# A change to a kernel

A Trainium2 kernel in raw Bass. Each change is traced through the code before it is run; then its result is given, and at the end why.

## The inputs

From the reference program:

~~~python
D_MODEL = 1024
BATCH = 1
SEQ = 128
DEPTH = 2
DEC_BATCH = 1
DEC_SEQ = 128
PAST_LEN = 128
GRID_W = 64
MIX_WIDTH = D_MODEL
HEAD_DIM = 64
ATT_WIDTH = MIX_WIDTH // 2
N_ATT_HEADS = ATT_WIDTH // HEAD_DIM
N_KV_HEADS = N_ATT_HEADS // 4
ML_WIDTH = MIX_WIDTH - ATT_WIDTH
N_ML_HEADS = 4
ML_HEAD_DIM = ML_WIDTH // N_ML_HEADS
MLSTM_CHUNK = 64
Q_BLOCK = 128
ROPE_BASE = 10000.0
N_EXPERTS = 16
N_EXPERT_GROUPS = 4
EXPERTS_PER_GROUP = N_EXPERTS // N_EXPERT_GROUPS
TOP_K = 2
D_EXPERT = 512
EPS = 1e-6
IN_WIDTHS = (ATT_WIDTH, N_KV_HEADS * HEAD_DIM, N_KV_HEADS * HEAD_DIM,
             ML_WIDTH, ML_WIDTH, ML_WIDTH, ML_WIDTH, 2 * N_ML_HEADS, 2 * N_ML_HEADS)
D_IN = sum(IN_WIDTHS)
kernel_name = 'hybrid_mlstm_gqa_grouped_moe_diffusion_step'
_drawn_inputs = setup_inputs
def setup_inputs(seed: int = 0) -> dict:
    key = jax.random.key(seed)
    ks = jax.random.split(key, 26)
    nrm = lambda k, shape, s=1.0: jax.random.normal(k, shape, jnp.float32) * s
    L = DEPTH
    return {
        'x_prompt': nrm(ks[0], (BATCH, SEQ, D_MODEL)),
        'x_sample': nrm(ks[1], (DEC_BATCH, DEC_SEQ, D_MODEL)),
        'c': nrm(ks[2], (DEC_BATCH, D_MODEL)),
        'cache_k': nrm(ks[3], (DEC_BATCH, L, PAST_LEN, N_KV_HEADS, HEAD_DIM)),
        'cache_v': nrm(ks[4], (DEC_BATCH, L, PAST_LEN, N_KV_HEADS, HEAD_DIM)),
        'state_C': nrm(ks[5], (DEC_BATCH, L, 2, N_ML_HEADS, ML_HEAD_DIM, ML_HEAD_DIM), 0.3),
        'state_n': nrm(ks[6], (DEC_BATCH, L, 2, N_ML_HEADS, ML_HEAD_DIM), 0.3),
        'state_m': nrm(ks[7], (DEC_BATCH, L, 2, N_ML_HEADS), 0.5),
        'c_ctx': nrm(ks[8], (D_MODEL,)),
        'w_mod': nrm(ks[9], (L, D_MODEL, 6 * D_MODEL), 0.5 * D_MODEL ** -0.5),
        'b_mod': nrm(ks[10], (L, 6 * D_MODEL), 0.02),
        'g_mix': 1.0 + nrm(ks[11], (L, D_MODEL), 0.1),
        'g_ffn': 1.0 + nrm(ks[12], (L, D_MODEL), 0.1),
        'w_in': nrm(ks[13], (L, D_MODEL, D_IN), D_MODEL ** -0.5),
        'b_igate': nrm(ks[14], (L, 2, N_ML_HEADS), 0.1),
        'b_fgate': jnp.linspace(3.0, 6.0, N_ML_HEADS, dtype=jnp.float32) + nrm(ks[15], (L, 2, N_ML_HEADS), 0.1),
        'g_q': 1.0 + nrm(ks[16], (L, HEAD_DIM), 0.1),
        'g_k': 1.0 + nrm(ks[17], (L, HEAD_DIM), 0.1),
        'g_mh': 1.0 + nrm(ks[18], (L, ML_WIDTH), 0.1),
        'w_out': nrm(ks[19], (L, MIX_WIDTH, D_MODEL), MIX_WIDTH ** -0.5),
        'w_router': nrm(ks[20], (D_MODEL, N_EXPERTS), D_MODEL ** -0.5),
        'b_router': nrm(ks[21], (N_EXPERTS,), 0.01),
        'w_e_gate': nrm(ks[22], (L, N_EXPERTS, D_MODEL, D_EXPERT), D_MODEL ** -0.5),
        'w_e_up': nrm(ks[23], (L, N_EXPERTS, D_MODEL, D_EXPERT), D_MODEL ** -0.5),
        'w_e_down': nrm(ks[24], (L, N_EXPERTS, D_EXPERT, D_MODEL), D_EXPERT ** -0.5),
    }
def setup_inputs(seed=0):
    import zlib
    import numpy as np
    out = dict(_drawn_inputs(seed))
    spreads = {}
    factors = {'g_q': 5.595, 'state_m': 2.681}
    for name, (base, spread) in spreads.items():
        noise = np.random.default_rng([zlib.crc32(name.encode()), seed]).standard_normal(out[name].shape)
        drawn = base * np.exp(spread * noise) if base else spread * noise
        out[name] = __import__('jax').numpy.asarray(drawn.astype(out[name].dtype))
    for name, factor in factors.items():
        out[name] = (out[name] * factor).astype(out[name].dtype)
    return out
~~~

## The kernel

This version passes the check below. Parts that the changes do not touch are left out, as marked.

~~~python
from collections import deque
from contextlib import ExitStack
import numpy as np
import concourse.bass as bass
from concourse import mybir
F32 = mybir.dt.float32
I32 = mybir.dt.int32
BF16 = mybir.dt.bfloat16
ALU = mybir.AluOpType
ACT = mybir.ActivationFunctionType
AX_X = mybir.AxisListType.X
P = 128
D = 1024
KD = D // P
DEPTH = 2
NB = 2
TOK = NB * P
GRID_W = 64
HD = 64
NQ = 8
NKV = 2
MH = 4
MD = 128
ML = MH * MD
E = 16
GROUPS = 4
F = 512
KF = F // P
EPS = 1e-6
ROPE_BASE = 10000.0
SLOTS = 32
PLACES = NB * SLOTS
PAIRS = E // 2
QUADS = E // 4
QW4 = 4 * SLOTS
MOD = 6 * D
MODC = MOD // P
QW = (NQ + NKV) * HD
# ... lines 39 to 47 left out
C_ID, C_KEEP, C_COS, C_SIN, C_IOTA, C_TIE, C_SELG, C_SELR, C_END = (
# ... lines 49 to 59 left out
    half = HD // 2
    freqs = (np.float32(ROPE_BASE) ** (-np.arange(0, half, 2, dtype=np.float32) / np.float32(half)))
    row = (t // GRID_W).astype(np.float32)[:, None] * freqs[None, :]
# ... lines 63 to 74 left out
SECTION_CHUNKS = {(l, s): (16 * s, 16) for l in range(DEPTH) for s in range(3)}
# ... lines 76 to 82 left out
def last_section(l):
    return later_sections(l)[-1]
# ... lines 85 to 87 left out
LATE = KD * P
# ... lines 89 to 93 left out
def bank_plan():
# ... lines 95 to 97 left out
    def put(key, bank, signalled=True):
        plan[key] = (bank, uses[bank], fulls[bank])
        uses[bank] += 1
        fulls[bank] += signalled
# ... lines 102 to 108 left out
    for l in range(DEPTH):
# ... lines 110 to 137 left out
        at = [0]
# ... lines 139 to 162 left out
            put((("logits", b), l), 4 + b)
# ... lines 164 to 175 stand in the diff
            if pair % 2 == 1 and pair < PAIRS - 1:
                for i in range(4):
                    put((("gather", pair // 2 + 1, i), l), i % 2)
# ... lines 179 to 188 stand in the diff
def weight_plan():
# ... lines 190 to 192 left out
    def put(key):
        slot = order.popleft()
        plan[key] = (slot, uses.get(slot, 0), last.get(slot))
        uses[slot] = uses.get(slot, 0) + 1
        last[slot] = key
        order.append(slot)
# ... lines 199 to 224 left out
def build(nc, t):
    banks, weights = bank_plan(), weight_plan()
    with ExitStack() as ctx:
        def sem(name):
            return ctx.enter_context(nc.semaphore(name))
        def sb(name, shape, dt=F32, where=ctx):
            return where.enter_context(nc.sbuf_tensor(name, shape, dt))
        ps = [ctx.enter_context(nc.psum_tensor(f"ps{i}", [P, 512], F32)) for i in range(8)]
# ... lines 233 to 236 left out
        xT = sb("xT", [P, KD, TOK])
        cT = sb("cT", [P, KD * NB + 30])
        cols = sb("cols", [P, DEPTH, ROWS_L])
        modc = sb("modc", [P, 2, MODC, NB])
# ... lines 241 to 247 left out
        C0 = sb("C0", [P, 2 * MH, MD + 1])
# ... lines 249 to 261 left out
        zeros = sb("zeros", [P, 1], BF16)
        count_i = sb("count_i", [P, DEPTH], I32)
        hT = sb("hT", [P, KD, TOK])
        ident = cst[:, C_ID:C_ID + P]
# ... lines 266 to 292 left out
        on = qkr[:, :, 0:NQ * HD]
        inter_s = hT.ap().rearrange("p k t -> p (k t)")[:, MH * TOK:MH * TOK + 6 * (MD + 1)].rearrange("p (n d e) -> p n d e", n=3, d=2)
        with ExitStack() as experts:
# ... lines 296 to 299 left out
            ye = sb("ye", [P, NB, D], where=experts)
# ... lines 301 to 310 left out
        gpick = lists[:, 4:8, :].rearrange("p k t -> p (k t)").rearrange("p (q b c) -> p q b c", q=QUADS, b=NB)
        hidT = ex[:, :].rearrange("p (k c) -> p k c", k=KF)
        scat = lists[:, 4:8, :]
        early = ye[:, :, :].rearrange("p b d -> p (b d)")
        awr = early[:, 0:(KD * NB + 1) * E]
        lr = early[:, 512:512 + TOK]
# ... lines 317 to 326 stand in the diff
        conde = prob[:, 1280:1280 + NB * KD].rearrange("p (b k) -> p b k", b=NB)
        bank_full = [sem(f"bank_full{i}") for i in range(8)]
        bank_read = [sem(f"bank_read{i}") for i in range(8)]
        slot_landed = [sem(f"slot_landed{i}") for i in range(OVER + 1)]
        mod_read = sem("mod_read")
        dve_step, act_step = sem("dve_step"), sem("act_step")
        const_in, x_in, cond_in, rows_in, small_in = (sem(n) for n in (
            "const_in", "x_in", "cond_in", "rows_in", "small_in"))
        gate_in = sem("gate_in")
        layer_in, state_out = sem("layer_in"), sem("state_out")
# ... lines 337 to 347 stand in the diff
                "spill_turn", "spill_landed", "spill_pick", "spill_gathered", "spill_in", "spill_hidden", "spill_exp",
                "spill_silu", "spill_act", "spill_turned", "spill_cols", "spill_down", "spill_back"))
        y_out, kv_out, m0_clear, eps_set = sem("y_out"), sem("kv_out"), sem("m0_clear"), sem("eps_set")
        first_read, last_half = sem("first_read"), sem("last_half")
        front_in = [sem(f"{g}_front_in") for g in HALVED]
        sum_step, late_step = sem("sum_step"), sem("late_step")
        def full(eng, key):
            bank, _, n = banks[key]
            eng.wait_ge(bank_full[bank], n + 1)
            return ps[bank]
        def taken(eng, *keys):
            for key in keys:
                bank, n, _ = banks[key]
                eng.wait_ge(bank_read[bank], n + 1)
        def free(key):
            return bank_read[banks[key][0]]
        def mod_row(l, s):
            n = section_slots(l, s)
            return ring[:, weights["mod", l, s, n - 1][0], 0:n * P]
# ... lines 367 to 381 left out
        def slot_space(slot):
# ... lines 383 to 392 stand in the diff
            return slot_space(SPILL_SLOTS[k])
# ... lines 394 to 403 left out
        def _(sp):
# ... lines 405 to 415 left out
            def was_read(key):
                if key[0] == "mod":
                    _, ml, ms, i = key
# ... lines 419 to 421 left out
                    if ms == 1 and i < section_slots(ml, ms) - 1:
                        sp.wait_ge(sum_step, sum_steps(ml) + 2 * NB * (i + 1))
                    elif ms == 3 and i < section_slots(ml, ms) - 1:
                        pass
                    elif i < section_slots(ml, ms) - 1:
                        sp.wait_ge(mod_read, section_reads(ml, ms, i + 1))
                    else:
                        full(sp, ("modcol", ml, ms))
                elif key[0] == "out":
                    full(sp, (("mix", 2 * key[2] + 1), key[1]))
                elif key[0] == "expert":
                    expert_read(*key[1:])
                else:
                    full(sp, ((key[0], 1), key[1]))
            def load_section(l, s, *which):
                first, chunks = SECTION_CHUNKS[l, s]
# ... lines 438 to 471 left out
            for l in range(DEPTH):
# ... lines 473 to 509 left out
                with sp.If(largest(sp, l) > SLOTS):
# ... lines 511 to 514 left out
                    with sp.Fori(0, E) as e:
                        sp.wait_ge(spill_turn[l], SPILLS * e + 1)
                        for k, w in enumerate((w_gate, w_up, w_down)):
# ... lines 518 to 528 stand in the diff
            def begin(key):
                bank, n, _ = banks[key]
                if n > 0:
                    pe.wait_ge(bank_read[bank], n)
                return ps[bank]
            def done(key, ins):
                ins.then_inc(bank_full[banks[key][0]], 1)
# ... lines 536 to 543 left out
            def late_rows(l, s):
                bank = begin(("modrow", l, s)) if s == 3 else ps[banks["modrow", l, s][0]]
                pe.wait_ge(late_step, NB * KD * (l + (s == 3)))
                for b in range(NB):
                    for g in range(4):
                        mm = pe.matmul(bank[32 * g:32 * g + 32, 0:LATE // 4], latelone[:, 31 - b:63 - b],
                                       latesum[b][:, g * LATE // 4:(g + 1) * LATE // 4], start=(s == 3 and b == 0), stop=(b == NB - 1),
                                       skip_group_check=s != 3)
                if s == 3:
                    done(("modrow", l, s), mm)
            def rows_past_late(l, s, *ks):
# ... lines 555 to 557 left out
                if 0 in ks:
                    pe.matmul(bank[:, :], zeros[:, :].broadcast_to([P, P]), zeros[:, :].broadcast_to([P, 512]), start=True, stop=False,
                              skip_group_check=True)
# ... lines 561 to 599 left out
            def section_columns(l, s):
                taken(pe, ("modrow", l, s))
                bank = begin(("modcol", l, s))
                for j in range(section_slots(l, s)):
                    mm = pe.transpose(bank[:, j * P:(j + 1) * P], mod_row(l, s)[:, j * P:(j + 1) * P], ident)
                done(("modcol", l, s), mm)
# ... lines 606 to 632 left out
            def warm(key, n, width=512):
                begin(key)
                for _ in range(n):
                    pe.matmul(ps[banks[key][0]][:, 0:width], zeros[:, :].broadcast_to([P, P]), zeros[:, :].broadcast_to([P, width]), start=True, stop=True)
# ... lines 637 to 677 left out
            for l in range(DEPTH):
# ... lines 679 to 942 left out
                fill = last_section(l)
                for i in range(4):
# ... lines 945 to 958 left out
                    if i == 2 and l + 1 < DEPTH:
                        rows_past_late(*fill, *FILLER[0])
                pe.wait_ge(part_ready, l + 1)
# ... lines 962 to 967 stand in the diff
                pe.wait_ge(sdot_ready, l + 1)
# ... lines 969 to 972 left out
                for b in range(NB):
                    taken(pe, (("logits", b), l))
                    mm = pe.matmul(bank[:, b * E:(b + 1) * E], lr[:, b * P:(b + 1) * P], cst[:, C_SELR:C_SELR + E],
                                   start=False, stop=(b == NB - 1), skip_group_check=True)
                done(("router", l), mm)
# ... lines 978 to 984 stand in the diff
                    if b == 1:
                        pe.wait_ge(h_p, HP_STEPS * l + (4, 6)[half])
                    if i != 2:
                        pe.wait_ge(h_a, HA_STEPS * l + 8 + (4, 8, None, 10)[i])
                    turned_rows = bank[:, :].rearrange("p (k q) -> p q k", k=KD)
                    for k in range(4):
                        mm = pe.transpose(turned_rows[:, 16 * k:16 * k + 16, :], h2[:, 4 * half + k, b * P:(b + 1) * P],
                                          ident.rearrange("p (q k) -> p q k", k=KD))
                    done((("tok", i), l), mm)
# ... lines 994 to 1002 left out
# ... lines 1003 to 1011 stand in the diff
# ... lines 1012 to 1040 left out
                def down(p):
                    w = [landed(("expert", l, p, 4 + j)).rearrange("p (k n) -> p k n", k=KF) for j in range(2)]
                    taken(pe, (("turn", p), l))
                    for part in range(2 if p == PAIRS - 1 else 1):
# ... lines 1045 to 1047 left out
                        for half in range(2):
                            key = (("down", p, half), l)
# ... lines 1050 to 1056 stand in the diff
                            if ks[-1] == KF - 1:
                                done(key, mm)
                def sums(b, dj):
                    return ps[4 + 2 * b + dj // 4][:, (dj % 4) * P:(dj % 4 + 1) * P]
# ... lines 1061 to 1067 left out
                def scatter_pair(p, lo, hi):
                    for dj in range(lo, hi):
                        if dj % 4 == 0:
                            taken(pe, (("down", p, dj // 4), l))
                        for b in range(NB):
                            r = slice(PLACES * b, PLACES * b + PLACES)
                            mm = pe.matmul(sums(b, dj), ye[r, p % 2, dj * P:(dj + 1) * P], scat[r, p // 2, p % 2 * P:(p % 2 + 1) * P],
# ... lines 1075 to 1080 stand in the diff
                        bank = begin((("scat", q), l))
# ... lines 1082 to 1090 left out
                def clear_sums():
                    for i in range(4):
                        taken(pe, (("scat", i), l))
                        begin((("y", i), l))
                        pe.matmul(ps[4 + i][:, :], zeros[:, :].broadcast_to([P, P]), zeros[:, :].broadcast_to([P, 512]), start=True, stop=False,
                                  skip_group_check=True)
                limit = []
                def pair(p):
                    q = p // 2
# ... lines 1100 to 1107 stand in the diff
                        scatter_quad(q - 1, 0, 4)
# ... lines 1109 to 1122 stand in the diff
                taken(pe, *[(("tok", i), l) for i in range(4)])
# ... lines 1124 to 1130 left out
                def spill(e, c):
                    n = SPILLS * e + c + 1
                    pe.wait_ge(spill_pick[l], n)
                    for k in range(KD):
                        for b in range(NB):
# ... lines 1136 to 1142 stand in the diff
                    for u in range(2):
# ... lines 1144 to 1153 left out
                    pe.wait_ge(spill_cols[l], n)
# ... lines 1155 to 1183 stand in the diff
            act.preload_act_table_set("natural_log_exp_and_others")
            for l in range(DEPTH):
                act.dma_start(rowsin[0:MODC, l, :], t["b_mod"][l].rearrange("(k c) -> k c", c=P)).then_inc(rows_in, 16)
# ... lines 1187 to 1192 left out
            for r in range(4):
                b, half = r // 2, r % 2
# ... lines 1195 to 1231 left out
            for l in range(DEPTH):
# ... lines 1233 to 1369 left out
                for h in range(MH):
                    ins = act.activation(cat[:, MH + h, 0:P], bank[:, h * P:(h + 1) * P], ACT.Copy,
                                         scale=cols[:, l, A_GMH + h:A_GMH + h + 1])
# ... lines 1373 to 1399 left out
                def pick_out(q, *which):
                    for i in which:
                        key = (("gather", q, i), l)
                        bank = full(act, key)
                        act.activation(xe[:, 2 * i:2 * i + 2, :].rearrange("p k (e b s) -> p b (k e) s", e=4, b=NB),
                                       bank[:, :].rearrange("p (b n s) -> p b n s", b=NB, n=8), ACT.Copy).then_inc(free(key), 1)
                def pair(p):
                    q, a = p // 2, p % 2
# ... lines 1408 to 1418 stand in the diff
                    bank = full(act, key)
# ... lines 1420 to 1430 stand in the diff
                    if p == 1:
                        count = largest(act, l)
                with act.If(count > SLOTS):
# ... lines 1434 to 1452 stand in the diff
            dve.memset(ones[:, :], 1.0).then_inc(ones_set, 1)
            dve.memset(zeros[:, :], 0.0).then_inc(ones_set, 1)
# ... lines 1455 to 1469 left out
            def modulation_columns(l, s):
                key = ("modcol", l, s)
                bank = full(dve, key)
                first, chunks = SECTION_CHUNKS[l, s]
                parts = 2 if (l, s) == last_section(0) else 1
                n = section_slots(l, s) // parts
                for part in range(parts):
                    span = slice(first + part * chunks // parts, first + (part + 1) * chunks // parts)
                    ins = dve.tensor_tensor(modc[:, l % 2, span, :].rearrange("p (g j) b -> p g j b", g=4),
                                            bank[:, part * n * P:(part + 1) * n * P].rearrange("p (j g r) -> p g j r", j=n, g=4)[:, :, :, 0:NB],
                                            per_col(cols[:, l, span].rearrange("p (g j) -> p g j", g=4), NB), ALU.add)
                ins.then_inc(free(key), 1)
                taken(dve, key)
                if s in (0, 2):
                    which, scale, g = (0, KD, A_GMIX) if s == 0 else (1, 4 * KD, A_GFFN)
                    dve.scalar_tensor_tensor(amp[:, l % 2, which, :, :], modc[:, l % 2, scale:scale + KD, :], 1.0,
                                             per_col(cols[:, l, g:g + KD], NB), ALU.add, ALU.mult).then_inc(mod_ready, 1)
# ... lines 1487 to 1531 left out
            def residual(l, name, gate, which=range(4)):
                for i in which:
                    key = ((name, i), l)
                    bank = full(dve, key)
                    for j in range(2):
                        for b in range(NB):
                            x = xT[:, 2 * i + j, b * P:(b + 1) * P]
                            c = j * TOK + b * P
                            ins = dve.scalar_tensor_tensor(x, bank[:, c:c + P], modc[:, l % 2, gate * KD + 2 * i + j, b:b + 1],
# ... lines 1541 to 1547 stand in the diff
                        dj, c = 4 * (i % 2) + j, i // 2
                        x = xT[:, dj, c * P:(c + 1) * P]
                        ins = dve.scalar_tensor_tensor(x, bank[:, j * P:(j + 1) * P], modc[:, l % 2, 5 * KD + dj, c:c + 1], x,
                                                       ALU.mult, ALU.add)
                    ins.then_inc(free(key), 1)
            for l in range(DEPTH):
# ... lines 1554 to 1845 left out
                step(dve.tensor_tensor(r(R_W), r(R_E), r(R_MASK), ALU.mult))
# ... lines 1847 to 1853 stand in the diff
                dve.tensor_copy(count_i[:, l:l + 1], r(R_X, 8, 9)).then_inc(free(key), 1)
                def pair(p):
                    n = 3 * PAIRS * l
                    dve.wait_ge(silu_exp, p + (PAIRS * l + 1))
# ... lines 1858 to 1860 left out
                    dve.wait_ge(silu_step, 3 * p + (n + 2))
                    dve.tensor_tensor(ex[:, :], full(dve, (("gate", p), l))[:, :], ex[:, :], ALU.mult).then_inc(silu_step, 1)
                    dve.wait_ge(silu_step, 3 * p + (n + 3))
                    dve.sem_inc(free((("gate", p), l)), 1)
# ... lines 1865 to 1880 stand in the diff
                        count = largest(dve, l)
                def spill(e, c):
# ... lines 1883 to 1890 left out
                    dve.wait_ge(spill_silu[l], m + 1)
                    for b in range(NB):
                        one = rt[:, R_G, bass.ds(e + b * E, 1)].broadcast_to([P, SLOTS])
                        ins = dve.tensor_tensor(sgate[:, b, :], spick[:, b, :], one, ALU.mult)
# ... lines 1895 to 1901 stand in the diff
                    dve.wait_ge(spill_silu[l], m + 3)
                    dve.reciprocal(some, some).then_inc(spill_silu[l], 1)
                    dve.wait_ge(spill_silu[l], m + 4)
                    dve.tensor_tensor(some, ps[2][0:PLACES, :], some, ALU.mult).then_inc(spill_silu[l], 1)
                    dve.wait_ge(spill_silu[l], m + 5)
                    dve.tensor_tensor(hid[0:PLACES, :, :].rearrange("p k q -> p q k"), ps[3][0:PLACES, :].rearrange("p (q k) -> p q k", k=KF),
                                      some.rearrange("p (q k) -> p q k", k=KF), ALU.mult).then_inc(spill_act[l], 1)
# ... lines 1909 to 1928 stand in the diff
                pool.dma_start(C0[:, :, 0:MD], t["state_C"][0, l].rearrange("a h d e -> d (a h) e")).then_inc(layer_in, 16)
# ... lines 1930 to 1955 left out
            for l in range(DEPTH):
# ... lines 1957 to 1976 left out
                taken(pool, (("C", MH - 1), l))
# ... lines 1978 to 1983 stand in the diff
                for k in range(6):
                    pool.tensor_scalar(h2[:, k, P:2 * P], sq2[:, k, P:2 * P], amp[:, l % 2, 1, k, 1:2],
                                       modc[:, l % 2, 3 * KD + k, 1:2], ALU.mult, ALU.add).then_inc(h_p, 1)
# ... lines 1987 to 1994 left out
                for h in range(2):
                    one = pick[:, 1, :, :].rearrange("p (q h e) c -> p q h e c", h=2, e=2)[:, :, 1 - h]
                    g = rt[:, R_G, E:2 * E].rearrange("p (q h e) -> p q h e", h=2, e=2)[:, :, 1 - h]
                    ins = pool.tensor_tensor(gpick[:, :, 1, h * PLACES:(h + 1) * PLACES].rearrange("p q (e c) -> p q e c", e=2),
                                             one, per_col(g, SLOTS), ALU.mult)
                ins.then_inc(gpick_ready, 1)
# ... lines 2001 to 2009 stand in the diff
        "b_router", "w_e_gate", "w_e_up", "w_e_down"]
_OUTS = [("y_prompt", (1, P, D)), ("y_sample", (1, P, D)), ("new_cache_k", (1, DEPTH, P, NKV, HD)),
# ... lines 2012 to 2027 left out
~~~

## The check

Each version is built for the chip and then run in the instruction-level simulator with its race detector on. The run must end, and the outputs must be finite and agree with the reference within bounds. A version can fail by a data race, a semaphore race, a deadlock, NaN or inf, wrong values, a read of memory that it has not written, or a refusal by the build. The simulator fills memory that was never written with NaN and refuses most reads of bytes that still belong to an earlier tile.

## Change 1, to the kernel above

~~~diff
--- before.py
+++ after.py
@@ -164,12 +164,17 @@
         turn("router")
         for i in range(4):
             turn(("tok", i))
+        if l + 1 == DEPTH:
+            put((("y", 0), l), 4)
+            put((("y", 1), l), 5)
         put(("pos", l), 6)
-        put(("count", l), 5)
+        if l + 1 == DEPTH:
+            put(("gt2", l), 6)
+        put(("count", l), 5 + l)
         for i, bank in enumerate((0, 3, 1, 2)):
             put((("gather", 0, i), l), bank)
-        for i in range(4):
-            put((("scat", i), l), 4 + i)
+        for i in range(4 if l + 1 < DEPTH else 2):
+            put((("scat", i), l), 4 + i + 2 * l)
         for pair in range(PAIRS):
             put((("gate", pair), l), 1)
             put((("up", pair), l), 2)
@@ -179,10 +184,8 @@
             put((("turn", pair), l), 3)
             put((("down", pair, 0), l), 3)
             put((("down", pair, 1), l), 2)
-        for i in range(4):
+        for i in range(4) if l + 1 < DEPTH else (2, 3):
             put((("y", i), l), 4 + i)
-    for r in range(4):
-        put(("out", r), r)
     return plan
 PROJ = {"mk": (1280, 512), "mq": (768, 512), "mv": (1792, 512), "aq": (0, 512), "akv": (512, 256),
         "mo": (2304, 512)}
@@ -317,10 +320,10 @@
         cmpa = early[:, 768:768 + P].rearrange("p (n i j) -> p n i j", i=4, j=4)
         late = lists[:, 0:4, :].rearrange("p k t -> p (k t)")
         spick, sgate = (late[:, c:c + PLACES].rearrange("p (b c) -> p b c", b=NB) for c in (0, PLACES))
-        sscat = late[0:PLACES, 128:128 + P]
+        sscat = late[:, 128:128 + P]
         shid = late[:, 384:384 + KF * PLACES].rearrange("p (k c) -> p k c", k=KF)
         xtok = ring[:, RING - 1, 0:NB * D].rearrange("p (b d) -> p b d", b=NB)
-        gated = hT[:, :, 0:P]
+        gt2 = C0[:, :, :].rearrange("p g e -> p (g e)")[:, 0:D]
         otok = sq2[:, :, :].rearrange("p k t -> p (k t)").rearrange("p (b d) -> p b d", b=NB)
         rowsin = prob[0:ROWS_L, 0:DEPTH * P].rearrange("p (l c) -> p l c", l=DEPTH)
         condr = prob[:, 1024:1024 + NB * KD].rearrange("p (b k) -> p b k", b=NB)
@@ -337,11 +340,11 @@
         names = ("ones_set cond_exp cond_silu mod_ready square_a square_v xr_ready h_a h_v h_p gate_plus awr_ready sdot_ready log1p scan_diff scan_exp "
                  "decay_exp decay_ready qk_sq qk_ssq qk_rstd qk_ready score_max kw_ready "
                  "head_rstd ml_ready head_sum part_ready c0_ready logit_max logit_exp mask_ready pick_ready gates_ready "
-                 "gpick_ready silu_exp silu_step gated_ready").split()
+                 "gpick_ready silu_exp silu_step gt2_bias").split()
         (ones_set, cond_exp, cond_silu, mod_ready, square_a, square_v, xr_ready, h_a, h_v, h_p, gate_plus, awr_ready, sdot_ready, log1p, scan_diff, scan_exp,
          decay_exp, decay_ready, qk_sq, qk_ssq, qk_rstd, qk_ready, score_max, kw_ready,
          head_rstd, ml_ready, head_sum, part_ready, c0_ready, logit_max, logit_exp, mask_ready, pick_ready, gates_ready,
-         gpick_ready, silu_exp, silu_step, gated_ready) = (sem(n) for n in names)
+         gpick_ready, silu_exp, silu_step, gt2_bias) = (sem(n) for n in names)
         (spill_turn, spill_landed, spill_pick, spill_gathered, spill_in, spill_hidden, spill_exp, spill_silu,
          spill_act, spill_turned, spill_cols, spill_down, spill_back) = (
             [sem(f"{n}{l}") for l in range(DEPTH)] for n in (
@@ -383,10 +386,13 @@
             if slot < RING:
                 return ring[:, slot, :]
             return over[:, :] if slot == OVER else beside[:, slot - RING, :]
-        def turned(p):
-            return p % 2 if p < PAIRS - 2 else 0
-        def out_rows(p):
-            if p < PAIRS - 2:
+        def turned(l, p):
+            return p % 2 if l + 1 < DEPTH and p < PAIRS - 2 else 0
+        def spilled(l, b):
+            first = (SLOTS if l + 1 < DEPTH else PLACES) * b
+            return slice(first, first + SLOTS)
+        def out_rows(l, p):
+            if l + 1 < DEPTH and p < PAIRS - 2:
                 return (slice(0, 64), p % 2), (slice(64, P), 1 - p % 2)
             return ((slice(0, P), p % 2),)
         def spill_weights(k):
@@ -518,11 +524,10 @@
                             sp.dma_start(spill_weights(k).rearrange("p (k n) -> p k n", k=(KD, KD, KF)[k]),
                                          w[l, e]).then_inc(spill_landed[l], 16)
                     sp.wait_ge(spill_turn[l], SPILLS * E + 1)
-            for b, name in enumerate(("y_prompt", "y_sample")):
-                for half in range(2):
-                    taken(sp, ("out", 2 * b + half))
-                    c = slice(half * 512, half * 512 + 512)
-                    sp.dma_start(t[name][0][:, c], otok[:, b, c]).then_inc(y_out, 16)
+            for b, half in ((0, 0), (1, 0), (1, 1)):
+                taken(sp, (("y", 2 * b + half), DEPTH - 1))
+                c = slice(half * 512, half * 512 + 512)
+                sp.dma_start(t[("y_prompt", "y_sample")[b]][0][:, c], otok[:, b, c]).then_inc(y_out, 16)
             sp.wait_ge(y_out, 16 * 2 * NB)
         @block.tensor
         def _(pe):
@@ -962,6 +967,25 @@
                 norm_sums(("ssq2", l), sq2, squares_before(l, 1), (0,), True, False)
                 raw_logits(l, 3)
                 norm_sums(("ssq2", l), sq2, squares_before(l, 1), (6, 7), False, True)
+                def own_rows(b):
+                    for half in range(2):
+                        bank = begin((("y", 2 * b + half), l))
+                        pe.matmul(bank[:, :], zeros[:, :].broadcast_to([P, P]), zeros[:, :].broadcast_to([P, 512]), start=True, stop=False,
+                                  skip_group_check=True)
+                        for k in range(4):
+                            pe.matmul(bank[:, k * P:(k + 1) * P], xT[:, 4 * half + k, b * P:(b + 1) * P], ident, start=False, stop=False,
+                                      skip_group_check=True)
+                def gate_over_places():
+                    taken(pe, ("modrow", l, 3))
+                    for half, key in enumerate((("modcol", l, 3), ("gt2", l))):
+                        bank = begin(key)
+                        for g in range(2 * half, 2 * half + 2):
+                            q, c = slice(32 * g, 32 * g + 32), (g - 2 * half) * LATE // 4
+                            for b in range(NB):
+                                mm = pe.matmul(bank[PLACES * b:PLACES * b + PLACES, c:c + LATE // 4],
+                                               ident[q, 32 * g + b:32 * g + b + 1].broadcast_to([32, PLACES]),
+                                               mod_row(l, 3)[q, 0:LATE // 4], start=True, stop=True)
+                        done(key, mm)
                 bank = begin(("router", l))
                 pe.matmul(bank[:, 0:2 * E], zeros[:, :].broadcast_to([P, P]), zeros[:, :].broadcast_to([P, 2 * E]), start=True, stop=False,
                           skip_group_check=True)
@@ -978,7 +1002,7 @@
                 if l + 1 < DEPTH:
                     rows_past_late(*fill, *FILLER[1])
                 else:
-                    warm((("tok", 0), l), 9)
+                    own_rows(0)
                 def token_rows(i):
                     b, half = i // 2, i % 2
                     bank = begin((("tok", i), l))
@@ -1003,9 +1027,13 @@
                 pe.matmul(bank[:, 0:E], keep[:, 0, :], m[0], start=True, stop=True)
                 done(("pos", l), pe.matmul(bank[:, E:2 * E], keep[:, 0, :], m[1], start=True, stop=True))
                 token_rows(2)
-                section_columns(*fill)
-                token_rows(3)
-                warm((("scat", 0), l), 3)
+                if l + 1 < DEPTH:
+                    section_columns(*fill)
+                    token_rows(3)
+                    warm((("scat", 0), l), 3)
+                else:
+                    token_rows(3)
+                    gate_over_places()
                 def gather(q, *which):
                     for i in which:
                         bank = begin((("gather", q, i), l))
@@ -1050,7 +1078,7 @@
                             bank = begin(key) if part == 0 else ps[banks[key][0]]
                             for k in ks:
                                 for g in range(4):
-                                    j, b = g % 2, (g // 2 + turned(p)) % 2
+                                    j, b = g % 2, (g // 2 + turned(l, p)) % 2
                                     c = j * PLACES + b * SLOTS
                                     mm = pe.matmul(bank[32 * g:32 * g + 32, :], hidT[:, k, c:c + SLOTS],
                                                    w[j][:, k, half * 512:(half + 1) * 512], start=(k == 0), stop=(k == KF - 1))
@@ -1075,6 +1103,25 @@
                                            start=False, stop=False, skip_group_check=True)
                             if p == PAIRS - 1 and dj % 4 == 3:
                                 done((("y", 2 * b + dj // 4), l), mm)
+                def scatter_rows(p, half):
+                    taken(pe, (("down", p, half), l))
+                    for b in range(NB):
+                        r = slice(PLACES * b, PLACES * b + PLACES)
+                        mm = pe.matmul(ps[4 + 2 * b + half][:, :], scat[r, p // 2, p % 2 * P:(p % 2 + 1) * P],
+                                       ye[r, p % 2, half * 512:(half + 1) * 512], start=False, stop=False, skip_group_check=True)
+                        if p == PAIRS - 1:
+                            done((("y", 2 * b + half), l), mm)
+                def scatter_maps_by_pair():
+                    pe.wait_ge(gpick_ready, l + 1)
+                    for i in range(2):
+                        bank = begin((("scat", i), l))
+                        for q in (2 * i, 2 * i + 1):
+                            for j in range(2):
+                                for b in range(NB):
+                                    c, at = (j + b) % 2 * PLACES, (q - 2 * i) * TOK + j * P
+                                    mm = pe.matmul(bank[PLACES * b:PLACES * b + PLACES, at:at + P],
+                                                   gpick[:, q, b, c:c + PLACES], ident, start=True, stop=True)
+                        done((("scat", i), l), mm)
                 def scatter_maps():
                     pe.wait_ge(gpick_ready, l + 1)
                     for q in range(QUADS):
@@ -1100,8 +1147,12 @@
                     refill = p % 2 == 1 and q + 1 < QUADS
                     into_hidden(p, 0)
                     into_hidden(p, 1)
-                    if p == 0:
+                    if p == 0 and l + 1 == DEPTH:
+                        scatter_maps_by_pair()
+                    elif p == 0:
                         scatter_maps()
+                    elif l + 1 == DEPTH:
+                        scatter_rows(p - 1, 0)
                     elif p == PAIRS - 1:
                         scatter_pair(p - 1, 0, 4)
                     elif p % 2 == 0:
@@ -1109,14 +1160,19 @@
                     if refill:
                         gather(q + 1, 0, 1)
                     turn_hidden(p)
-                    if p == PAIRS - 1:
+                    if p > 0 and l + 1 == DEPTH:
+                        scatter_rows(p - 1, 1)
+                    elif p == PAIRS - 1:
                         scatter_pair(p - 1, 4, KD)
                     elif p % 2 == 0 and p > 0:
                         scatter_quad(q - 1, 4, KD)
                     if refill:
                         gather(q + 1, 2, 3)
                     if p == 0:
-                        clear_sums()
+                        if l + 1 < DEPTH:
+                            clear_sums()
+                        else:
+                            own_rows(1)
                         limit.append(largest(pe, l))
                     down(p)
                 pe.wait_ge(pick_ready, 2 * l + 1)
@@ -1136,7 +1192,7 @@
                             at = k * PLACES + b * SLOTS
                             pe.matmul(ps[0][:, at:at + SLOTS], htok[:, b, k, :], spick[:, b, :], start=True, stop=True)
                     for b in range(NB):
-                        mm = pe.matmul(ps[1][SLOTS * b:SLOTS * b + SLOTS, 0:P], sgate[:, b, :], ident, start=True, stop=True)
+                        mm = pe.matmul(ps[1][spilled(l, b), 0:P], sgate[:, b, :], ident, start=True, stop=True)
                     mm.then_inc(spill_gathered[l], 1)
                     pe.wait_ge(spill_in[l], n)
                     pe.wait_ge(spill_landed[l], 48 * e + 48)
@@ -1155,29 +1211,34 @@
                     w = spill_weights(2).rearrange("p (k n) -> p k n", k=KF)
                     for half in range(2):
                         for k in range(KF):
-                            mm = pe.matmul(ps[half][0:PLACES, :], shid[:, k, :], w[:, k, half * 512:(half + 1) * 512],
-                                           start=(k == 0), stop=(k == KF - 1))
+                            for b in range(NB):
+                                mm = pe.matmul(ps[half][spilled(l, b), :], shid[:, k, SLOTS * b:SLOTS * b + SLOTS],
+                                               w[:, k, half * 512:(half + 1) * 512], start=(k == 0), stop=(k == KF - 1))
                     mm.then_inc(spill_down[l], 1)
                     pe.wait_ge(spill_back[l], n)
-                    for dj in range(KD):
-                        for b in range(NB):
-                            r = slice(SLOTS * b, SLOTS * b + SLOTS)
-                            mm = pe.matmul(sums(b, dj), ye[r, 0, dj * P:(dj + 1) * P], sscat[r, :],
-                                           start=False, stop=False, skip_group_check=True)
+                    if l + 1 < DEPTH:
+                        for dj in range(KD):
+                            for b in range(NB):
+                                r = spilled(l, b)
+                                mm = pe.matmul(sums(b, dj), ye[r, 0, dj * P:(dj + 1) * P], sscat[r, :],
+                                               start=False, stop=False, skip_group_check=True)
+                    else:
+                        for half in range(2):
+                            for b in range(NB):
+                                r = spilled(l, b)
+                                mm = pe.matmul(ps[4 + 2 * b + half][:, :], sscat[r, :], ye[r, 0, half * 512:(half + 1) * 512],
+                                               start=False, stop=False, skip_group_check=True)
                     mm.then_inc(spill_turn[l], 1)
                 with pe.If(limit[0] > SLOTS):
                     taken(pe, (("down", PAIRS - 1, 0), l), (("down", PAIRS - 1, 1), l))
                     with pe.Fori(0, E) as e:
                         with pe.Fori(0, SPILLS) as c:
                             spill(e, c)
-                scatter_pair(PAIRS - 1, 0, KD)
-            for r in range(4):
-                b, half = r // 2, r % 2
-                taken(pe, (("y", 2 * b + half), DEPTH - 1))
-                bank = begin(("out", r))
-                for k in range(4):
-                    mm = pe.transpose(bank[:, k * P:(k + 1) * P], xT[:, 4 * half + k, b * P:(b + 1) * P], ident)
-                done(("out", r), mm)
+                if l + 1 < DEPTH:
+                    scatter_pair(PAIRS - 1, 0, KD)
+                else:
+                    scatter_rows(PAIRS - 1, 0)
+                    scatter_rows(PAIRS - 1, 1)
         @block.scalar
         def _(act):
             note, settle, step = stepper(act, act_step)
@@ -1408,11 +1469,15 @@
                     refill = a == 1 and q + 1 < QUADS
                     bank = full(act, (("gate", p), l))
                     act.activation(ex[:, :], bank[:, :], ACT.Exp, scale=-1.0).then_inc(silu_exp, 1)
-                    if p == 0:
+                    if p == 0 and l + 1 < DEPTH:
                         for i in (0, 2):
                             key = (("scat", i), l)
                             bank = full(act, key)
                             act.activation(scat[:, i, :], bank[:, 0:TOK], ACT.Copy).then_inc(free(key), 1)
+                    elif p == 0:
+                        key = (("scat", 0), l)
+                        bank = full(act, key)
+                        act.activation(scat[:, 0:2, :], bank[:, :].rearrange("p (q c) -> p q c", q=2), ACT.Copy).then_inc(free(key), 1)
                     if refill:
                         pick_out(q + 1, 0, 1)
                     key = (("turn", p), l)
@@ -1420,11 +1485,12 @@
                     act.activation(ex[:, :], bank[:, :], ACT.Copy).then_inc(free(key), 1)
                     if refill:
                         pick_out(q + 1, 2, 3)
-                    key = (("down", p, 0), l)
-                    bank = full(act, key)
-                    for r, plane in out_rows(p):
-                        ins = act.activation(ye[r, plane, 0:512], bank[r, :], ACT.Copy)
-                    ins.then_inc(free(key), 1)
+                    if l + 1 < DEPTH:
+                        key = (("down", p, 0), l)
+                        bank = full(act, key)
+                        for r, plane in out_rows(l, p):
+                            ins = act.activation(ye[r, plane, 0:512], bank[r, :], ACT.Copy)
+                        ins.then_inc(free(key), 1)
                 pick_out(0, 0, 1, 2, 3)
                 for p in range(PAIRS):
                     pair(p)
@@ -1434,19 +1500,13 @@
                     with act.Fori(1, SPILLS * E + 1) as n:
                         act.wait_ge(spill_hidden[l], n)
                         act.activation(ex[0:PLACES, :], ps[2][0:PLACES, :], ACT.Exp, scale=-1.0).then_inc(spill_exp[l], 1)
-            taken(act, ("modcol", *last_section(DEPTH - 1)))
             for half in range(2):
-                key = (("y", 2 + half), DEPTH - 1)
+                c = slice(half * 512, half * 512 + 512)
+                key = (("y", half), DEPTH - 1)
                 bank = full(act, key)
-                for j in range(4):
-                    dj = 4 * half + j
-                    ins = act.activation(gated[:, dj, :], bank[:, j * P:(j + 1) * P], ACT.Copy,
-                                         scale=modc[:, (DEPTH - 1) % 2, 5 * KD + dj, 1:2])
-                ins.then_inc(gated_ready, 1)
-            for r in (0, 1, 3):
-                c = slice(r % 2 * 512, r % 2 * 512 + 512)
-                bank = full(act, ("out", r))
-                act.activation(otok[:, r // 2, c], bank[:, :], ACT.Copy).then_inc(free(("out", r)), 1)
+                act.activation(otok[:, 0, c], bank[:, :], ACT.Copy).then_inc(free(key), 1)
+            taken(act, (("y", 1), DEPTH - 1))
+            act.dma_start(t["y_prompt"][0][:, 512:1024], otok[:, 0, 512:1024]).then_inc(y_out, 16)
         @block.vector
         def _(dve):
             note, settle, step = stepper(dve, dve_step)
@@ -1541,7 +1601,7 @@
                                                            x, ALU.mult, ALU.add)
                     ins.then_inc(free(key), 1)
             def add_experts(l):
-                for i in range(4) if l + 1 < DEPTH else (0, 1):
+                for i in range(4):
                     key = (("y", i), l)
                     bank = full(dve, key)
                     for j in range(4):
@@ -1847,7 +1907,14 @@
                 step(dve.tensor_reduce(r(R_X, 6, 8), beb(R_W), AX_X, ALU.add))
                 step(dve.reciprocal(r(R_X, 6, 8), r(R_X, 6, 8)))
                 dve.tensor_tensor(beb(R_G), beb(R_W), per_col(r(R_X, 6, 8), E), ALU.mult).then_inc(gates_ready, 1)
-                modulation_columns(*last_section(l))
+                if l + 1 < DEPTH:
+                    modulation_columns(*last_section(l))
+                else:
+                    dve.wait_ge(gt2_bias, 16)
+                    for half, key in enumerate((("modcol", l, 3), ("gt2", l))):
+                        c = slice(half * 512, half * 512 + 512)
+                        dve.tensor_tensor(gt2[:, c], full(dve, key)[:, :], gt2[:, c], ALU.add).then_inc(free(key), 1)
+                    taken(dve, ("modcol", l, 3), ("gt2", l))
                 key = ("count", l)
                 bank = full(dve, key)
                 step(dve.tensor_reduce(r(R_X, 8, 9), bank[:, 0:2 * E], AX_X, ALU.max))
@@ -1865,16 +1932,26 @@
                     key = (("up", p), l)
                     bank = full(dve, key)
                     dve.tensor_tensor(hid[:, :, :].rearrange("p k q -> p (k q)"), bank[:, :], ex[:, :], ALU.mult).then_inc(free(key), 1)
-                    if p == 0:
+                    if p == 0 and l + 1 < DEPTH:
                         for i in (1, 3):
                             key = (("scat", i), l)
                             bank = full(dve, key)
                             dve.tensor_copy(scat[:, i, :], bank[:, 0:TOK]).then_inc(free(key), 1)
-                    key = (("down", p, 1), l)
-                    bank = full(dve, key)
-                    for r, plane in out_rows(p):
-                        ins = dve.tensor_copy(ye[r, plane, 512:1024], bank[r, :])
-                    ins.then_inc(free(key), 1)
+                    elif p == 0:
+                        key = (("scat", 1), l)
+                        bank = full(dve, key)
+                        dve.tensor_copy(scat[:, 2:4, :], bank[:, :].rearrange("p (q c) -> p q c", q=2)).then_inc(free(key), 1)
+                    if l + 1 < DEPTH:
+                        key = (("down", p, 1), l)
+                        bank = full(dve, key)
+                        for r, plane in out_rows(l, p):
+                            ins = dve.tensor_copy(ye[r, plane, 512:1024], bank[r, :])
+                        ins.then_inc(free(key), 1)
+                    else:
+                        for half in range(2):
+                            key, c = (("down", p, half), l), slice(half * 512, half * 512 + 512)
+                            bank = full(dve, key)
+                            dve.tensor_tensor(ye[:, p % 2, c], bank[:, :], gt2[:, c], ALU.mult).then_inc(free(key), 1)
                 for p in range(PAIRS):
                     pair(p)
                     if p == 1:
@@ -1895,7 +1972,9 @@
                     ins.then_inc(spill_pick[l], 1)
                     dve.wait_ge(spill_gathered[l], n)
                     dve.tensor_copy(xe[:, 0:2, :].rearrange("p k c -> p (k c)"), ps[0][:, :]).then_inc(spill_silu[l], 1)
-                    dve.tensor_copy(sscat, ps[1][0:PLACES, 0:P]).then_inc(spill_in[l], 1)
+                    for b in range(NB):
+                        ins = dve.tensor_copy(sscat[spilled(l, b), :], ps[1][spilled(l, b), 0:P])
+                    ins.then_inc(spill_in[l], 1)
                     some = ex[0:PLACES, :]
                     dve.wait_ge(spill_exp[l], n)
                     dve.tensor_scalar(some, some, 1.0, None, ALU.add).then_inc(spill_silu[l], 1)
@@ -1909,20 +1988,27 @@
                     dve.wait_ge(spill_turned[l], n)
                     dve.tensor_copy(shid[:, :, :].rearrange("p k c -> p (k c)"), ps[1][:, 0:KF * PLACES]).then_inc(spill_cols[l], 1)
                     dve.wait_ge(spill_down[l], n)
-                    dve.tensor_copy(ye[0:PLACES, 0, 0:512], ps[0][0:PLACES, :]).then_inc(spill_silu[l], 1)
-                    dve.tensor_copy(ye[0:PLACES, 0, 512:1024], ps[1][0:PLACES, :]).then_inc(spill_back[l], 1)
+                    for half, moved in enumerate((spill_silu[l], spill_back[l])):
+                        c = slice(half * 512, half * 512 + 512)
+                        for b in range(NB):
+                            r = spilled(l, b)
+                            if l + 1 < DEPTH:
+                                ins = dve.tensor_copy(ye[r, 0, c], ps[half][r, :])
+                            else:
+                                ins = dve.tensor_tensor(ye[r, 0, c], ps[half][r, :], gt2[r, c], ALU.mult)
+                        ins.then_inc(moved, 1)
                 with dve.If(count > SLOTS):
                     dve.sem_inc(spill_turn[l], 1)
                     with dve.Fori(0, E) as e:
                         with dve.Fori(0, SPILLS) as c:
                             spill(e, c)
                     dve.wait_ge(spill_turn[l], SPILLS * E + 1)
-                add_experts(l)
-            dve.wait_ge(gated_ready, 2)
-            x = xT[:, 4:8, P:2 * P]
-            dve.tensor_tensor(x, x, gated[:, 4:8, :], ALU.add).then_inc(free((("y", 3), DEPTH - 1)), 1)
-            bank = full(dve, ("out", 2))
-            dve.tensor_copy(otok[:, 1, 0:512], bank[:, :]).then_inc(free(("out", 2)), 1)
+                if l + 1 < DEPTH:
+                    add_experts(l)
+            for half in range(2):
+                key, c = (("y", 2 + half), DEPTH - 1), slice(half * 512, half * 512 + 512)
+                bank = full(dve, key)
+                dve.tensor_copy(otok[:, 1, c], bank[:, :]).then_inc(free(key), 1)
         @block.gpsimd
         def _(pool):
             def layer_loads(l):
@@ -1978,6 +2064,8 @@
                 pool.dma_start(t["new_state_C"][0, l].rearrange("a h d e -> d (a h) e"), Cn[:, :, 0:MD]).then_inc(state_out, 16)
                 taken(pool, ("nT", l))
                 pool.dma_start(t["new_state_n"][0, l].rearrange("a h c -> (a h) c"), nst[:, :]).then_inc(state_out, 16)
+                if l + 1 == DEPTH:
+                    pool.dma_start(gt2, t["b_mod"][l, 5 * D:6 * D].partition_broadcast(P)).then_inc(gt2_bias, 16)
                 pool.wait_ge(state_out, 16 * STATE_OUTS * (l + 1))
                 pool.wait_ge(mod_ready, 2 * l + 3)
                 pool.wait_ge(xr_ready, XR_STEPS * l + 6)
@@ -2001,9 +2089,6 @@
                 if l + 1 < DEPTH:
                     full(pool, (("y", 3), l))
                     layer_loads(l + 1)
-            pool.wait_ge(gated_ready, 1)
-            x = xT[:, 0:4, P:2 * P]
-            pool.tensor_tensor(x, x, gated[:, 0:4, :], ALU.add).then_inc(free((("y", 2), DEPTH - 1)), 1)
             pool.wait_ge(kv_out, 32 * DEPTH)
 _INS = ["x_prompt", "x_sample", "c", "cache_k", "cache_v", "state_C", "state_n", "state_m", "c_ctx", "w_mod",
         "b_mod", "g_mix", "g_ffn", "w_in", "b_igate", "b_fgate", "g_q", "g_k", "g_mh", "w_out", "w_router",
~~~

### Trace

1. Hunks in order.
- `bank_plan`, layer 1: y0 on bank 4, y1 on 5, `gt2` on 6 after `pos`, `count` on 6, scat on 6 and 7, y2 and y3 on 6 and 7; the `out` keys go.
- `sscat` widens to 128 partitions; `gated` goes; `gt2` is columns 0:1024 of `C0`.
- Semaphore `gated_ready` becomes `gt2_bias`.
- `turned`, `spilled`, `out_rows` take the layer.
- SP stores three output pieces, ACT the fourth.
- PE gains `own_rows`, `gate_over_places`, `scatter_rows`, `scatter_maps_by_pair`; the final transposes go.
- In layer 1 `section_columns(*fill)` is replaced by `gate_over_places()`.
- ACT copies one scat bank and y0, y1; it no longer copies `down` in layer 1.
- DVE adds the bias into `gt2`, multiplies both `down` halves by it, copies y2, y3.
- Pool loads `b_mod` into `gt2`; its last addition goes.

2. Is the layer-1 arithmetic the same residual? `own_rows` clears the bank with a `start=True` zero matmul, then multiplies `xT[:, 4 * half + k, b * P:(b + 1) * P]` by `ident`: the result is token rows by model columns, which is x. `scatter_rows` adds `scat.T @ ye`, 64 rows of contraction. For b=0 the rows are 0:64 into bank 4+half, for b=1 rows 64:128 into bank 6+half. Nothing sets `start` again, so the written bits hold. The layout stands.

3. Do the places agree? With `turned` 0, `down` writes g=0..3 with j=0,1,0,1 and b=0,0,1,1, so partitions 64b+32j. The map uses c = (j+b)%2*64. For b=1, j=0 that is c=64, h=1, and Pool wrote index `1 - h` = 0 there. For j=1, c=0, h=0, index 1. Columns `at` are 0,128 for q=2i and 256,384 for q=2i+1, which the copy `"p (q c) -> p q c"` puts in `scat[:, q, ...]`. The maps match pair p at `scat[r, p // 2, p % 2 * P:...]`.

4. Does the ye plane survive? Pair p writes plane p%2. `scatter_rows(p, ·)` is issued in pair p+1 before `down(p+1)`. DVE writes the plane again only after `full` of `down` for p+2, issued later on PE, and the Trainium skill's tensor engine page states matmuls complete in program order. For p=0, p=1 and p=6 the order is the same; p=7 is scattered after the spill, which writes plane 0 only. `scatter_rows(7)` reads plane 1.

5. Bank 6 in layer 1, from `pos` on: pos, gt2, count, scat0, y2. PE issues pos, then `gate_over_places`, later the scat maps and `own_rows(1)`. DVE reads gt2 before count. The count matmul itself is left out, between `gather` and `down`. No cycle appears in the printed lines: `gt2` needs `gt2_bias`, which Pool issues after the nT bank is taken.

6. Output semaphores: SP issues three stores of 16 and ACT one, total 64 = `16 * 2 * NB`. ACT waits on its own y1 copy by `taken(act, (("y", 1), DEPTH - 1))`. Each SP store is behind its `taken`. The count closes.

7. `gt2` bytes: `C0` holds 8*129 = 1032 columns, 1024 are used. Pool's load follows `taken(pool, (("C", MH - 1), l))` and the nT bank. Which instructions read `C0` last is in omitted lines, so this stays open without weight. DVE waits `gt2_bias` 16 before adding, and `taken` orders its later reads.

8. Values of the gate: `mod_row` has b at row 32g+b, 256 columns per g. `ident[q, 32g+b]` broadcast to 64 columns is a one-hot over 32 rows, so the output at partitions 64b..64b+63 is row b of group g. g=0,1 fill columns 0:256 and 256:512 of the first bank, g=2,3 of the second. Bias `5 * D:6 * D` is in the same order. The values are right.

9. Who may overwrite `mod_row(l, 3)` while it is read? It is `ring[:, weights["mod", l, s, n - 1][0], 0:n * P]`, the ring slot of the section's last load. SP refills a slot after `was_read`; for i = n-1 that is `full(sp, ("modcol", ml, ms))`. In the old `section_columns`, `done(("modcol", l, s), mm)` sat on the last transpose, so that wait covered every read.

10. Now `gate_over_places` runs two halves. Half 0, key `("modcol", l, 3)`: g=0,1, four matmuls reading partitions 0:64 of the slot, then `done(key, mm)`. Half 1, key `("gt2", l)`: `begin` waits for bank 6 to be read of `pos`, then four matmuls read `mod_row(l, 3)[q, 0:LATE // 4]` for q = 64:96 and 96:128. Those reads come after the only increment that SP's `full` waits for. SP's DMA into the slot may therefore start while g=2,3 are still to be read.

11. Is there a refill? Layer 1 loads 8 pairs of 6 expert pieces, 48 loads. An `out` or expert down piece is up to 4096 fp32 over its slots, and SBUF has 224 KiB per partition, so the ring is far shorter than 48. `order.popleft()` and `order.append(slot)` rotate it, so a slot is refilled in load order. The section's weights were loaded before the pieces that follow it, so SP meets this slot before having to wait on those pieces' readers. Could another SP wait cover half 1? The printed waits ahead of it concern keys loaded earlier, whose reads precede the gate. The load order itself is in omitted lines; the printed rotation gives no cover. `largest(sp, l)` comes only at the spill after the loads. So a write of the ring slot and PE reads of it are unordered.

12. A second place in the same function: contraction over 32 rows puts g=0 in row tile 0 and g=1 in row tile 32, both into one bank and the same quadrants (b=0 partitions 0:64 for each). Nothing waits between them. The Trainium skill's PSUM page says different row tiles must not access one bank at the same time and that software must keep them apart. The row-split matmuls of `scatter_rows` use different banks for the two b; this one does not. Whether the simulator counts this pair is not shown, but it points to the same kind of failure.

13. Spill: `spilled(1, b)` is rows 64b..64b+31, `sscat` and `ye` are written on those rows before use, and `shid` columns 32b are split likewise. Its two row tiles also go to different banks. This closes.

14. Weighing: arithmetic, maps, plane reuse, bank counts and output semaphores hold. The missing order is between the SP refill after `("modcol", 1, 3)` and the PE reads of half 1 on partitions 64:128 of that slot, with the row-tile pair in one bank beside it. The forecast is a data race, met before any wrong value would show; the reservation is the load order left out.

Verdict before the run: it fails with a data race (chance of passing: 14 in 100).

### Result

The version failed with a data race.

~~~text
PsumBankConflict: PSUM bank conflict (core 0): PE WRITE(ps7) and the earlier PE WRITE(ps7) both use PSUM bank 7, partitions 0-31, and nothing orders them: the earlier instruction is PE instruction #1982 and engine PE is only synchronized with PE instructions through #1963. PSUM collision: two Tensor Engine matmuls from different row tiles (stationary operands at SBUF partitions 0 and 32, tiling mode 32x64) write the same PSUM bank quadrant (partitions 0-63 and 0-63) without ordering. The PE array runs different row tiles of one tiling mode concurrently; on trn2 this is NRT error 1004 (PSUM_COLLISION) at 4 or more fp32 columns per matmul and silently wrong sums at 1-2 columns.
Prior Instruction I-3133 :  PE Matmult wait:S[bank_read7]>=16 out=[dt.float32@ps7_set:[[512, 64], [1, 256]]] in=[dt.float32@ring_set+8192:[[28672, 32], [1, 256]], dt.float32@cst_set:[[800, 32], [0, 64]]] start_tensor_calc=True stop_tensor_calc=True tile_size=(32, 64) tile_position=(0, 0) 
Current Instruction I-3135 :  PE Matmult out=[dt.float32@ps7_set+256:[[512, 64], [1, 256]]] in=[dt.float32@ring_set+925696:[[28672, 32], [1, 256]], dt.float32@cst_set+25632:[[800, 32], [0, 64]]] start_tensor_calc=True stop_tensor_calc=True tile_size=(32, 64) tile_position=(32, 0) 
~~~

## Trying a fix

Step 12 names it: I-3133 is group 0 of `gate_over_places`, tile_position (0, 0); I-3135 is group 1, (32, 0); both write ps7. One row tile must serve every group. Step 10's early `modcol` signal is mended too.

~~~diff
--- before.py
+++ after.py
@@ -978,12 +978,12 @@
                 def gate_over_places():
                     taken(pe, ("modrow", l, 3))
-                    for half, key in enumerate((("modcol", l, 3), ("gt2", l))):
+                    for half, key in ((1, ("gt2", l)), (0, ("modcol", l, 3))):
                         bank = begin(key)
                         for g in range(2 * half, 2 * half + 2):
-                            q, c = slice(32 * g, 32 * g + 32), (g - 2 * half) * LATE // 4
+                            c = (g - 2 * half) * LATE // 4
                             for b in range(NB):
                                 mm = pe.matmul(bank[PLACES * b:PLACES * b + PLACES, c:c + LATE // 4],
-                                               ident[q, 32 * g + b:32 * g + b + 1].broadcast_to([32, PLACES]),
-                                               mod_row(l, 3)[q, 0:LATE // 4], start=True, stop=True)
+                                               ident[:, 32 * g + b:32 * g + b + 1].broadcast_to([P, PLACES]),
+                                               mod_row(l, 3)[:, 0:LATE // 4], start=True, stop=True)
                         done(key, mm)
                 bank = begin(("router", l))
~~~

A full 128-row one-hot picks the same row, and every group now uses row tile 0. `late_rows` fills all four 32-row groups, and the old transposes read all 128 rows, so no NaN should enter. With `gt2` first, the `modcol` signal follows every read of the slot; both banks keep their order and counts. The remaining risk is what this fault hid: the omitted last readers of `C0`, and the new output path. Chance of passing: 75 in 100.

The patched version passed the check.

The run confirms that no race is left that the simulator sees; the patched version was not run on a chip. The patch cures the row-tile fault. The reordering for step 10 was not tested alone and is not proven. "One row tile must serve every group" is too strong: a semaphore wait between groups, or separate banks, would also do. Given up are the 32-row tiles and DVE's overlap of the `modcol` addition with the `gt2` half.

## Why change 1 failed

The deciding rule is in the message and on the Trainium skill's PSUM page: different row tiles may not access one bank at the same time, and software must order them. Disjoint columns do not help, nor does program order on the PE queue. Before the change `section_columns` transposed whole 128-partition slices, so a single row tile wrote the bank. Half 1 had the same pattern with g=2 and g=3 in bank 6.

A chip would be harmed: the page measured error 1004 at four or more fp32 columns per matmul, and each matmul here writes 256.

The trace in hindsight. The class was right, but the trace's leading cause was not the reported one. Step 12 names the exact pair, and the result settles its doubt whether "the simulator counts this pair": it does. Step 14 is false where it makes the order "between the SP refill" and the half 1 reads the reported fault and puts the row-tile pair beside it.

Steps 9 to 11 rest partly on the omitted load order, and the run of the failing version stopped before it could bear on their race. The patched version does not have it: the `modcol` half is issued last, so its `done` follows the reads of both halves. Steps 5 and 7 also lean on left-out lines. The arithmetic of steps 2, 3, 6 and 8 recounts correctly.

To carry over. When a change gives matmuls contractions over part of the 128 rows, check whether two that fall in different row tiles of one tiling mode write the same bank and a common quadrant with no wait between them; disjoint columns and queue order do not protect them.
